# Weight low-part conversion by accumulating DMA, paired eviction in the half-split matmul, and the kernel's start-up loads and PE warm-up

A Trainium2 kernel in Tile, reviewed for correctness before it was run.

## The reference

~~~python
import math
import jax, jax.numpy as jnp
from jax import lax
import numpy as np
D_MODEL = 1024
BATCH = 1
SEQ = 512
DEPTH = 2
ATTN_WIDTH = D_MODEL // 2
RNN_WIDTH = D_MODEL - ATTN_WIDTH
DIFF_HEAD_DIM = 64
N_DIFF_HEADS = ATTN_WIDTH // (2 * DIFF_HEAD_DIM)
V_HEAD_DIM = 2 * DIFF_HEAD_DIM
ROT_DIM = DIFF_HEAD_DIM // 4
ROPE_THETA = 500000.0
LRU_BLOCK = 64
N_LRU_BLOCKS = RNN_WIDTH // LRU_BLOCK
CONV_WIDTH = 4
LRU_C = 8.0
D_FF = 4 * D_MODEL
PLE_DIM = 256
Q_BLOCK = 128
EPS = 1e-6
IN_WIDTH = 3 * ATTN_WIDTH + 2 * RNN_WIDTH
def rms_norm(x, g):
    xf = x.astype(jnp.float32)
    y = xf * lax.rsqrt(jnp.mean(xf * xf, axis=-1, keepdims=True) + EPS)
    return (y * g.astype(jnp.float32)).astype(x.dtype)
def partial_rope(x, positions):
    half = ROT_DIM // 2
    inv_freq = ROPE_THETA ** (-jnp.arange(half, dtype=jnp.float32) * 2.0 / ROT_DIM)
    ang = positions.astype(jnp.float32)[..., None] * inv_freq
    cos = jnp.cos(ang)[:, :, None, None, :]
    sin = jnp.sin(ang)[:, :, None, None, :]
    xr = x[..., :ROT_DIM].astype(jnp.float32)
    x1, x2 = xr[..., :half], xr[..., half:]
    rot = jnp.concatenate([x1 * cos - x2 * sin, x2 * cos + x1 * sin], axis=-1)
    return jnp.concatenate([rot.astype(x.dtype), x[..., ROT_DIM:]], axis=-1)
def diff_attention(q, k, v, lam):
    B, S = q.shape[0], q.shape[1]
    nb = S // Q_BLOCK
    scale = DIFF_HEAD_DIM ** -0.5
    qb = q.reshape(B, nb, Q_BLOCK, N_DIFF_HEADS, 2, DIFF_HEAD_DIM).transpose(1, 0, 2, 3, 4, 5)
    q_idx = jnp.arange(S).reshape(nb, Q_BLOCK)
    k_idx = jnp.arange(S)
    def block(args):
        q_blk, qi = args
        s = jnp.einsum('bqhcd,bkhcd->bhcqk', q_blk, k).astype(jnp.float32) * scale
        mask = qi[:, None] >= k_idx[None, :]
        s = jnp.where(mask, s, -jnp.inf)
        pr = jax.nn.softmax(s, axis=-1)
        attn = pr[:, :, 0] - lam * pr[:, :, 1]
        return jnp.einsum('bhqk,bkhe->bqhe', attn.astype(v.dtype), v)
    out = lax.map(block, (qb, q_idx))
    return out.transpose(1, 0, 2, 3, 4).reshape(B, S, N_DIFF_HEADS, V_HEAD_DIM)
def causal_depthwise_conv(x, w, b):
    y = lax.conv_general_dilated(
        x, w[:, None, :].astype(x.dtype), window_strides=(1,),
        padding=[(CONV_WIDTH - 1, 0)],
        dimension_numbers=('NWC', 'WIO', 'NWC'),
        feature_group_count=x.shape[-1])
    return y + b
def rg_lru(x, w_a, b_a, w_x, b_x, lam_param):
    B, S, _ = x.shape
    xb = x.reshape(B, S, N_LRU_BLOCKS, LRU_BLOCK)
    r = jax.nn.sigmoid((jnp.einsum('bsgi,gij->bsgj', xb, w_a).reshape(B, S, RNN_WIDTH) + b_a).astype(jnp.float32))
    i = jax.nn.sigmoid((jnp.einsum('bsgi,gij->bsgj', xb, w_x).reshape(B, S, RNN_WIDTH) + b_x).astype(jnp.float32))
    log_a = -LRU_C * r * jax.nn.softplus(-lam_param.astype(jnp.float32))
    a = jnp.exp(log_a)
    b = jnp.sqrt(-jnp.expm1(2.0 * log_a)) * (i * x.astype(jnp.float32))
    def combine(left, right):
        a_l, b_l = left
        a_r, b_r = right
        return a_l * a_r, a_r * b_l + b_r
    _, h = lax.associative_scan(combine, (a, b), axis=1)
    return h.astype(x.dtype)
def first_inputs(seed: int = 0) -> dict:
    key = jax.random.key(seed)
    ks = jax.random.split(key, 24)
    f32 = jnp.float32
    nrm = lambda k, shape, s: jax.random.normal(k, shape, f32) * s
    gain = lambda k, shape: 1.0 + 0.05 * jax.random.normal(k, shape, f32)
    a0 = jax.random.uniform(ks[15], (DEPTH, RNN_WIDTH), f32, 0.9, 0.999)
    s0 = a0 ** (1.0 / LRU_C)
    lru_lambda = jnp.log(s0) - jnp.log1p(-s0)
    positions = jnp.broadcast_to(jnp.arange(SEQ, dtype=jnp.int32)[None, :], (BATCH, SEQ))
    return {
        'x': nrm(ks[0], (BATCH, SEQ, D_MODEL), 1.0),
        'p': nrm(ks[1], (DEPTH, BATCH, SEQ, PLE_DIM), 1.0),
        'positions': positions,
        'w_in': nrm(ks[2], (DEPTH, D_MODEL, IN_WIDTH), D_MODEL ** -0.5),
        'w_out': nrm(ks[3], (DEPTH, D_MODEL, D_MODEL), D_MODEL ** -0.5),
        'g_mix': gain(ks[4], (DEPTH, D_MODEL)),
        'g_subln': gain(ks[5], (DEPTH, V_HEAD_DIM)),
        'lam_q': nrm(ks[6], (DEPTH, 2, DIFF_HEAD_DIM), 0.1),
        'lam_k': nrm(ks[7], (DEPTH, 2, DIFF_HEAD_DIM), 0.1),
        'conv_w': nrm(ks[8], (DEPTH, CONV_WIDTH, RNN_WIDTH), CONV_WIDTH ** -0.5),
        'conv_b': nrm(ks[9], (DEPTH, RNN_WIDTH), 0.01),
        'w_gate_a': nrm(ks[10], (DEPTH, N_LRU_BLOCKS, LRU_BLOCK, LRU_BLOCK), LRU_BLOCK ** -0.5),
        'b_gate_a': nrm(ks[11], (DEPTH, RNN_WIDTH), 0.01),
        'w_gate_x': nrm(ks[12], (DEPTH, N_LRU_BLOCKS, LRU_BLOCK, LRU_BLOCK), LRU_BLOCK ** -0.5),
        'b_gate_x': nrm(ks[13], (DEPTH, RNN_WIDTH), 0.01),
        'lru_lambda': lru_lambda,
        'g_mlp': gain(ks[14], (DEPTH, D_MODEL)),
        'w_mlp_in': nrm(ks[16], (DEPTH, D_MODEL, D_FF), D_MODEL ** -0.5),
        'w_mlp_out': nrm(ks[17], (DEPTH, D_FF, D_MODEL), D_FF ** -0.5),
        'g_ple': gain(ks[18], (DEPTH, D_MODEL)),
        'w_ple_gate': nrm(ks[19], (DEPTH, D_MODEL, D_MODEL), D_MODEL ** -0.5),
        'w_ple_proj': nrm(ks[20], (DEPTH, PLE_DIM, D_MODEL), PLE_DIM ** -0.5),
        'g_final': gain(ks[21], (D_MODEL,)),
    }
def first_block(x, p, positions, w_in, w_out, g_mix, g_subln, lam_q, lam_k, conv_w, conv_b,
              w_gate_a, b_gate_a, w_gate_x, b_gate_x, lru_lambda, g_mlp, w_mlp_in, w_mlp_out,
              g_ple, w_ple_gate, w_ple_proj, g_final):
    B, S, _ = x.shape
    h = x
    A, R = ATTN_WIDTH, RNN_WIDTH
    for l in range(DEPTH):
        hn = rms_norm(h, g_mix[l])
        proj = hn @ w_in[l]
        q, k, v, xr, gr = jnp.split(proj, [A, 2 * A, 3 * A, 3 * A + R], axis=-1)
        q = partial_rope(q.reshape(B, S, N_DIFF_HEADS, 2, DIFF_HEAD_DIM), positions)
        k = partial_rope(k.reshape(B, S, N_DIFF_HEADS, 2, DIFF_HEAD_DIM), positions)
        v = v.reshape(B, S, N_DIFF_HEADS, V_HEAD_DIM)
        lam_init = 0.8 - 0.6 * math.exp(-0.3 * l)
        dots = jnp.sum(lam_q[l].astype(jnp.float32) * lam_k[l].astype(jnp.float32), axis=-1)
        lam = jnp.exp(dots[0]) - jnp.exp(dots[1]) + lam_init
        o = diff_attention(q, k, v, lam)
        o = (rms_norm(o, g_subln[l]) * (1.0 - lam_init)).reshape(B, S, A)
        xc = causal_depthwise_conv(xr, conv_w[l], conv_b[l])
        y = rg_lru(xc, w_gate_a[l], b_gate_a[l], w_gate_x[l], b_gate_x[l], lru_lambda[l])
        y = y * jax.nn.gelu(gr)
        h = h + jnp.concatenate([o, y], axis=-1) @ w_out[l]
        hm = rms_norm(h, g_mlp[l])
        h = h + jnp.square(jax.nn.relu(hm @ w_mlp_in[l])) @ w_mlp_out[l]
        gate = jax.nn.sigmoid(rms_norm(h, g_ple[l]) @ w_ple_gate[l])
        h = h + gate * (p[l] @ w_ple_proj[l])
    return rms_norm(h, g_final)
CHUNK = 64
POOL_WIDTH = D_MODEL // 2
POOL_WINDOWS = (2, 4, 8, 16)
N_POOL_GROUPS = len(POOL_WINDOWS)
POOL_GROUP = POOL_WIDTH // N_POOL_GROUPS
ATTN_WIDTH_2 = D_MODEL - POOL_WIDTH
HEAD_DIM = 64
N_HEADS = ATTN_WIDTH_2 // HEAD_DIM
ROPE_DIM = HEAD_DIM // 4
IDX_HEADS = 8
IDX_DIM = 64
IDX_ROPE_DIM = IDX_DIM // 4
TOPK_MAX = 256
Q_BLOCK_2 = 64
D_FF_2 = 4 * D_MODEL
SPLITS = (POOL_WIDTH, ATTN_WIDTH_2, ATTN_WIDTH_2, ATTN_WIDTH_2, IDX_HEADS * IDX_DIM, IDX_DIM, IDX_HEADS)
IN_WIDTH_2 = sum(SPLITS)
SPLIT_POINTS = tuple(int(v) for v in np.cumsum(SPLITS)[:-1])
def rms_norm_2(x, g):
    xf = x.astype(jnp.float32)
    y = xf * lax.rsqrt(jnp.mean(xf * xf, axis=-1, keepdims=True) + EPS)
    return (y * g.astype(jnp.float32)).astype(x.dtype)
def rope_partial(x, pos, rot_dim):
    half = rot_dim // 2
    inv = ROPE_THETA ** (-jnp.arange(half, dtype=jnp.float32) / half)
    ang = pos.astype(jnp.float32)[..., None] * inv
    cos = jnp.cos(ang)[:, :, None, :]
    sin = jnp.sin(ang)[:, :, None, :]
    x1 = x[..., :half].astype(jnp.float32)
    x2 = x[..., half:rot_dim].astype(jnp.float32)
    rot = jnp.concatenate([x1 * cos - x2 * sin, x2 * cos + x1 * sin], axis=-1)
    return jnp.concatenate([rot.astype(x.dtype), x[..., rot_dim:]], axis=-1)
def pool_mixer(u, w_pool, pool_scale):
    B, S, _ = u.shape
    ug = u.reshape(B, S, N_POOL_GROUPS, POOL_GROUP)
    cs = jnp.cumsum(ug.astype(jnp.float32), axis=1)
    t = jnp.arange(S)
    outs = []
    for g, w in enumerate(POOL_WINDOWS):
        c = cs[:, :, g]
        lagged = jnp.pad(c, ((0, 0), (w, 0), (0, 0)))[:, :S]
        cnt = jnp.minimum(t + 1, w).astype(jnp.float32)[None, :, None]
        outs.append((c - lagged) / cnt - ug[:, :, g].astype(jnp.float32))
    d = jnp.stack(outs, axis=2).astype(u.dtype)
    y = jnp.einsum('bsgc,gcd->bsgd', d, w_pool)
    return y.reshape(B, S, POOL_WIDTH) * pool_scale
def dsa_attention(q, k, v, iq, ik, iw, topk):
    B, S = q.shape[0], q.shape[1]
    n_blocks = S // Q_BLOCK_2
    key_chunk = jnp.arange(S) // CHUNK
    ik32 = ik.astype(jnp.float32)
    def block(i):
        start = i * Q_BLOCK_2
        qb = lax.dynamic_slice_in_dim(q, start, Q_BLOCK_2, axis=1)
        iqb = lax.dynamic_slice_in_dim(iq, start, Q_BLOCK_2, axis=1).astype(jnp.float32)
        iwb = lax.dynamic_slice_in_dim(iw, start, Q_BLOCK_2, axis=1).astype(jnp.float32)
        q_chunk = (start + jnp.arange(Q_BLOCK_2)) // CHUNK
        allowed = key_chunk[None, :] <= q_chunk[:, None]
        logits = jnp.einsum('bqhd,bsd->bqhs', iqb, ik32) * (IDX_DIM ** -0.5)
        score = jnp.einsum('bqh,bqhs->bqs', iwb, jax.nn.relu(logits))
        score = jnp.where(allowed[None], score, -jnp.inf)
        top_val, top_idx = lax.top_k(score, topk)
        valid = jnp.isfinite(top_val)
        kg = jax.vmap(lambda kk, idx: kk[idx])(k, top_idx)
        vg = jax.vmap(lambda vv, idx: vv[idx])(v, top_idx)
        s = jnp.einsum('bqhd,bqkhd->bqhk', qb.astype(jnp.float32), kg.astype(jnp.float32)) * (HEAD_DIM ** -0.5)
        s = jnp.where(valid[:, :, None, :], s, -jnp.inf)
        p = jax.nn.softmax(s, axis=-1)
        o = jnp.einsum('bqhk,bqkhd->bqhd', p, vg.astype(jnp.float32))
        return o.astype(q.dtype)
    out = lax.map(block, jnp.arange(n_blocks))
    return jnp.transpose(out, (1, 0, 2, 3, 4)).reshape(B, S, N_HEADS * HEAD_DIM)
def second_inputs(seed: int = 0) -> dict:
    key = jax.random.key(seed)
    ks = jax.random.split(key, 12)
    f32 = jnp.float32
    def gain(k):
        return 1.0 + 0.02 * jax.random.normal(k, (DEPTH, D_MODEL), f32)
    x = jax.random.normal(ks[0], (BATCH, SEQ, D_MODEL), f32)
    positions = jnp.broadcast_to(jnp.arange(SEQ, dtype=jnp.int32)[None, :], (BATCH, SEQ)).astype(jnp.int32)
    return {
        "x": x,
        "positions": positions,
        "g_pre_mix": gain(ks[1]),
        "w_in": jax.random.normal(ks[2], (DEPTH, D_MODEL, IN_WIDTH_2), f32) * D_MODEL ** -0.5,
        "w_pool": jax.random.normal(ks[3], (DEPTH, N_POOL_GROUPS, POOL_GROUP, POOL_GROUP), f32) * POOL_GROUP ** -0.5,
        "pool_scale": 1.0 + 0.02 * jax.random.normal(ks[4], (DEPTH, POOL_WIDTH), f32),
        "w_out": jax.random.normal(ks[5], (DEPTH, D_MODEL, D_MODEL), f32) * D_MODEL ** -0.5,
        "g_post_mix": gain(ks[6]),
        "g_pre_ffn": gain(ks[7]),
        "w_ff1": jax.random.normal(ks[8], (DEPTH, D_MODEL, D_FF_2), f32) * D_MODEL ** -0.5,
        "w_ff2": jax.random.normal(ks[9], (DEPTH, D_FF_2, D_MODEL), f32) * D_FF_2 ** -0.5,
        "g_post_ffn": gain(ks[10]),
    }
def second_block(x, positions, g_pre_mix, w_in, w_pool, pool_scale, w_out, g_post_mix,
              g_pre_ffn, w_ff1, w_ff2, g_post_ffn):
    B, S, _ = x.shape
    topk = min(TOPK_MAX, S // 4)
    for l in range(DEPTH):
        h = rms_norm_2(x, g_pre_mix[l])
        proj = h @ w_in[l]
        u_pool, q, k, v, iq, ik, iw = jnp.split(proj, SPLIT_POINTS, axis=-1)
        q = rope_partial(q.reshape(B, S, N_HEADS, HEAD_DIM), positions, ROPE_DIM)
        k = rope_partial(k.reshape(B, S, N_HEADS, HEAD_DIM), positions, ROPE_DIM)
        v = v.reshape(B, S, N_HEADS, HEAD_DIM)
        iq = rope_partial(iq.reshape(B, S, IDX_HEADS, IDX_DIM), positions, IDX_ROPE_DIM)
        ik = rope_partial(ik[:, :, None, :], positions, IDX_ROPE_DIM)[:, :, 0, :]
        iw = iw * (IDX_HEADS ** -0.5)
        a_out = pool_mixer(u_pool, w_pool[l], pool_scale[l])
        b_out = dsa_attention(q, k, v, iq, ik, iw, topk)
        mix = jnp.concatenate([a_out, b_out], axis=-1) @ w_out[l]
        x = x + rms_norm_2(mix, g_post_mix[l])
        h = rms_norm_2(x, g_pre_ffn[l])
        f = jnp.square(jax.nn.relu(h @ w_ff1[l])) @ w_ff2[l]
        x = x + rms_norm_2(f, g_post_ffn[l])
    return x
def setup_inputs(seed=0):
    out = dict(first_inputs(seed))
    for name, value in second_inputs(seed + 1).items():
        if name != "x":
            out[name + "_2"] = value
    return out
def reference(
    x, p, positions, w_in, w_out, g_mix, g_subln, lam_q, lam_k, conv_w, conv_b, w_gate_a,
    b_gate_a, w_gate_x, b_gate_x, lru_lambda, g_mlp, w_mlp_in, w_mlp_out, g_ple, w_ple_gate,
    w_ple_proj, g_final, positions_2, g_pre_mix_2, w_in_2, w_pool_2, pool_scale_2, w_out_2,
    g_post_mix_2, g_pre_ffn_2, w_ff1_2, w_ff2_2, g_post_ffn_2,
):
    x = first_block(
        x, p, positions, w_in, w_out, g_mix, g_subln, lam_q, lam_k, conv_w, conv_b, w_gate_a,
        b_gate_a, w_gate_x, b_gate_x, lru_lambda, g_mlp, w_mlp_in, w_mlp_out, g_ple, w_ple_gate,
        w_ple_proj, g_final,
    )
    return second_block(
        x, positions_2, g_pre_mix_2, w_in_2, w_pool_2, pool_scale_2, w_out_2, g_post_mix_2,
        g_pre_ffn_2, w_ff1_2, w_ff2_2, g_post_ffn_2,
    )
_drawn_inputs = setup_inputs
def setup_inputs(seed=0):
    import zlib
    import numpy as np
    out = dict(_drawn_inputs(seed))
    spreads = {}
    factors = {'lam_q': 2.939,
     'b_gate_a': 47.118,
     'b_gate_x': 24.263,
     'g_ple': 4.136,
     'pool_scale_2': 3.275,
     'g_post_mix_2': 2.8,
     'g_pre_ffn_2': 3.048,
     'g_post_ffn_2': 9.744}
    for name, (base, spread) in spreads.items():
        noise = np.random.default_rng([zlib.crc32(name.encode()), seed]).standard_normal(out[name].shape)
        drawn = base * np.exp(spread * noise) if base else spread * noise
        out[name] = __import__('jax').numpy.asarray(drawn.astype(out[name].dtype))
    for name, factor in factors.items():
        out[name] = (out[name] * factor).astype(out[name].dtype)
    return out
~~~

## The kernel before

This version passed the check below.

Parts that the change does not touch are left out, as marked.

~~~python
import math
from contextlib import ExitStack
import concourse.bass as bass
import concourse.tile as tile
from concourse import mybir
from concourse._compat import with_exitstack
F32 = mybir.dt.float32
F32R = mybir.dt.float32r
I32 = mybir.dt.int32
AF = mybir.ActivationFunctionType
OP = mybir.AluOpType
D = 1024
S = 512
T = 4
DEPTH = 2
H1, E1 = 4, 128
H2, E2 = 8, 64
FF = 4096
EPS = 1e-6
TOPK = 128
THETA = 500000.0
WINDOWS = (2, 4, 8, 16)
PC = 1024
ORDER = {"w_out": (4, 5, 6, 7, 0, 1, 2, 3), "w_out_2": (2, 3, 0, 1, 4, 5, 6, 7)}
NX = 11
URGENT = 250
LD, LC, LH = 4, 3, 4
IDX_SCALE = 8 ** -0.5
ALL = slice(0, 512)
HALVES = (slice(0, 256), slice(256, 512))
NEG = -3.0e38
MARK = -3.4e38
BIG = 1.0e30
MAGIC = 12582912.0
def _param_cols():
    n = 0
    out = {}
    for name, w in (("g_mix", 16), ("g_mlp", 16), ("g_ple", 16), ("g_final", 8), ("conv_w", 32),
                    ("conv_b", 8), ("b_gate_a", 8), ("b_gate_x", 8), ("lru_lambda", 8),
                    ("g_subln", 2), ("g_pre_mix_2", 16), ("pool_scale_2", 8), ("g_post_mix_2", 16),
                    ("g_pre_ffn_2", 16), ("g_post_ffn_2", 16)):
        out[name] = (n, w)
        n += w
    return out, n
PCOLS, NPAR = _param_cols()
def _plan():
    plan = []
    def grp(name, l, n0, k0, nk, step, w):
        for k in range(k0, k0 + nk, step):
            plan.append((name, l, n0, k, step, w))
    def mlp(a, b, l):
# ... lines 52 to 66 left out
        for g in range(2):
            grp("w_ple_proj", l, g * 512, 0, 2, 2, 512)
            grp("w_ple_gate", l, g * 512, 0, 8, 2, 512)
    for l in range(DEPTH):
        for k0, nk in ((0, 4), (4, 4)) if l == 0 else [(k, 2) for k in range(0, 8, 2)]:
            for n0, w in ((0, 256), (256, 328)):
                grp("index", l, n0, k0, nk, 2, w)
        for n0 in (512, 1024, 1536):
            grp("w_in_2", l, n0, 0, 8, 2, 512)
        for n0 in (256, 0):
            grp("w_in_2", l, n0, 0, 8, 4, 256)
        for n0 in range(0, D, 512):
            grp("w_out_2", l, n0, 0, 4, 2, 512)
        for g in range(2):
            grp("w_out_2", l, g * 512, 4, 4, 2, 512)
        mlp("w_ff1_2", "w_ff2_2", l)
    return plan
PLAN = _plan()
ON_POOL = ("w_in", "index", "w_in_2", "w_out", "w_out_2")
@with_exitstack
def two_blocks_kernel(ctx: ExitStack, tc: tile.TileContext, io):
    nc = tc.nc
    V, A, G, SY = nc.vector, nc.scalar, nc.gpsimd, nc.sync
    def behind(r, last):
        tc.add_manual_dep(r.ins, last.name, mybir.DependencyInfo(
            mybir.DependencyClass.NoSync, mybir.DependencyReason.DATA), reason="issue order")
    class Lane:
        def __init__(self, eng, on=False, last=None):
            self.eng, self.on, self.last = eng, on, last
        def __getattr__(self, name):
            f = getattr(self.eng, name)
            def put(*a, **k):
                r = f(*a, **k)
                if self.on:
                    if self.last is not None:
                        behind(r, self.last)
                    self.last = r.ins
                return r
            return put
    V, PE = Lane(V), Lane(nc.tensor, True)
    PS = bass.MemoryType.PSUM
    const = ctx.enter_context(tc.tile_pool(name="const", bufs=1))
    xp = ctx.enter_context(tc.tile_pool(name="acts", bufs=1))
    pp = ctx.enter_context(tc.tile_pool(name="psT", bufs=1, space=PS))
# ... lines 111 to 114 left out
    class Tags:
        def __init__(self, pool, **tags):
            self.pool, self.tags = pool, tags
        def __call__(self, tag, dt=None, shape=None):
            sh, d, n = self.tags[tag]
            return self.pool.tile(shape or sh, dt or d, name=nm(tag), tag=tag, bufs=n)
    C512 = [128, 512]
    P = Tags(xp, X=([128, 2, 512], F32R, NX), raw=([128, PC], F32, 2), wh=([128, PC], F32R, 4),
# ... lines 123 to 127 left out
    def bank():
        return banks_("B")
    st = {"i": 0, "ld": 0, "cv": 0}
    raws, his, los, keep = {}, {}, {}, {}
    where, n1, n2 = {}, 0, 0
    for i, e in enumerate(PLAN):
        if e[0] == "index":
            where[i] = io["wx"][n2][:, :e[4] * e[5]]
            n2 += 1
        else:
            where[i] = io["w"][n1]
            n1 += 1
    def w_load():
        i = st["ld"]
        st["ld"] += 1
        n = PLAN[i][4] * PLAN[i][5]
        raws[i] = P("raw")
        SY.dma_start(raws[i][:, :n], where[i])
    def w_conv():
        i = st["cv"]
        st["cv"] += 1
        n = PLAN[i][4] * PLAN[i][5]
        r = raws.pop(i)
        h_, l_ = keep[PLAN[i]]() if PLAN[i] in keep else (P("wh"), P("wl"))
        if i == 0:
            for a in range(0, n, n // 2):
                b = slice(a, a + n // 2)
                A.activation(h_[:, b], r[:, b], AF.Copy)
                V.tensor_sub(l_[:, b], r[:, b], h_[:, b].bitcast(F32))
            his[i], los[i] = h_, l_
            return
        g = A.activation(h_[:, :n], r[:, :n], AF.Copy)
        if "bcast" in st:
            behind(g, st["bcast"].ins)
        if PLAN[i][0] in ON_POOL and PLAN[i][0] != "index" and PLAN[i] not in keep and i > 3:
            g = A.activation(l_[:, :n], r[:, :n], AF.Copy, scale=-1.0)
            if "bcast" in st:
                behind(g, st["bcast"].ins)
            G.dma_start(l_[:, :n], where[i], accum_op=OP.add)
        elif PLAN[i][0] in ON_POOL and PLAN[i][:2] != ("index", 0) or PLAN[i][0] == "w_ff1_2" and PLAN[i][2] == 0:
            for a in range(0, n, n // 2):
                b = slice(a, a + n // 2)
                g = G.tensor_sub(l_[:, b], r[:, b], h_[:, b].bitcast(F32))
                if "rsqrt" in st:
                    behind(g, st["rsqrt"].ins)
        else:
            V.tensor_sub(l_[:, :n], r[:, :n], h_[:, :n].bitcast(F32))
        his[i], los[i] = h_, l_
    def w_ahead(n=0):
        i = st["i"] + n
        while st["cv"] < len(PLAN) and (st["cv"] <= i + LC or st["cv"] <= i + LH and PLAN[st["cv"]] in keep):
            if st["ld"] <= st["cv"]:
                w_load()
            w_conv()
            if st["ld"] < min(st["cv"] + LD - LC, len(PLAN)):
                w_load()
    def take(e):
        i = st["i"]
        assert PLAN[i] == e, (PLAN[i], e)
        w_ahead()
        st["i"] += 1
        n, w = e[4] * e[5], e[5]
        return (his.pop(i)[:, :n].rearrange("p (k c) -> p k c", c=w),
                los.pop(i)[:, :n].rearrange("p (k c) -> p k c", c=w))
    def gemm_t(X, name, l, n0, k0, nk, banks, evict, w=512, fine=False):
        step = min(PC // w, nk)
        for kp in range(k0, k0 + nk, step):
            wh, wl = take((name, l, n0, kp, step, w))
            for k2 in range(step):
                k = kp - k0 + k2
                for c in range(w // 128):
                    cs = slice(c * 128, c * 128 + 128)
                    o = banks[c]
                    PE.matmul(o, wh[:, k2, cs], X[k][:, 0], start=k == 0, stop=False)
                    PE.matmul(o, wh[:, k2, cs], X[k][:, 1], start=False, stop=False)
                    PE.matmul(o, wl[:, k2, cs], X[k][:, 0], start=False, stop=k == nk - 1)
                    if (fine or w == 256) and (k < nk - 1 or c < w // 128 - 1):
                        yield
                if not fine and w != 256 and k < nk - 1:
                    yield
        for c in range(w // 128):
            evict(c, banks[c])
        yield
    def gemm_h(X, name, l, cols, k0, nk, split, evict, hooks):
        bk = {}
        def piece(ws, n0, kp, hf):
            for i in hf:
                if (i, n0) not in bk:
                    bk[i, n0] = [bank() for _ in range(2)]
            for k2 in range(2):
                k = kp - k0 + k2
                for c in range(4):
                    cs = slice(c * 128, c * 128 + 128)
                    for i in hf:
                        o = bk[i, n0][c // 2][:, c % 2 * 256:c % 2 * 256 + 256]
                        x = X[k][:, :, HALVES[i]]
                        a = dict(skip_group_check=True)
                        PE.matmul(o, ws[0][:, k2, cs], x[:, 0], start=k == 0 and c % 2 == 0, stop=False, **a)
                        PE.matmul(o, ws[0][:, k2, cs], x[:, 1], start=False, stop=False, **a)
                        PE.matmul(o, ws[1][:, k2, cs], x[:, 0], start=False, stop=k == nk - 1 and c % 2 == 1, **a)
                if len(hf) == 1:
                    for at, f in hooks:
                        if at == (i, seen[i]):
                            f()
                    seen[i] += 1
        seen = [0, 0]
        for n0 in cols:
            for kp in range(k0, k0 + split, 2):
                piece(take((name, l, n0, kp, 2, 512)), n0, kp, (0, 1))
        kept = {}
        for i in range(2):
            for n0 in cols:
                for kp in range(k0 + split, k0 + nk, 2):
                    if i == 0:
                        kept[n0, kp] = take((name, l, n0, kp, 2, 512))
                    piece(kept[n0, kp], n0, kp, (i,))
                for c in range(4):
                    evict(n0 // 128 + c, bk[i, n0][c // 2][:, c % 2 * 256:c % 2 * 256 + 256], HALVES[i])
    def keep_in(F, name, l, n0, ks):
        for k in ks:
            keep[name, l, n0, k, 2, 512] = lambda: [F("F").rearrange("p a b -> p (a b)") for _ in range(2)]
    def gemm_n(X, name, l, n0, w, outs, evict, toks=range(4), got=None, pack=False):
        for kp in range(0, 8, 2):
            e = (name, l, n0, kp, 2, w)
            wh, wl = take(e) if got is None or e not in got else got[e]
            if got is not None:
                got[e] = wh, wl
            for k2 in range(2):
                k = kp + k2
                for t in toks:
                    ts = slice(t * 128, t * 128 + 128)
                    st_ = dict(start=k == 0 and not (pack and t % 2), skip_group_check=pack)
                    PE.matmul(outs[t], X[k][:, 0, ts], wh[:, k2, :], stop=False, **st_)
                    st_["start"] = False
                    PE.matmul(outs[t], X[k][:, 0, ts], wl[:, k2, :], stop=False, **st_)
                    PE.matmul(outs[t], X[k][:, 1, ts], wh[:, k2, :], stop=k == 7 and not (pack and t % 2 == 0), **st_)
                    if k < 7 or t != toks[-1]:
                        yield
        for t in toks:
            evict(t, outs[t])
        yield
    def run(g, n=10 ** 9, at=None):
        for i in range(n):
            if next(g, g) is g:
                return
            if at and i in at:
                at[i]()
    def weave(acts, g, n):
        done = 0
        for i, f in enumerate(acts):
            f()
            want = (i + 1) * n // len(acts)
            run(g, want - done)
            done = want
        run(g)
    par = const.tile([128, NPAR], F32, name="par")
    h = [const.tile([128, S], F32, name=f"h{k}") for k in range(8)]
    for k in range(8):
        SY.dma_start(h[k], io["xT"][:, k, :])
        if k == 0:
            SY.dma_start(par, io["par"])
        if k in (0, 3):
            w_load()
    def col(name, l, i, n=1):
        o, w = PCOLS[name]
        per = w // DEPTH if name != "g_final" else 0
        return par[:, o + l * per + i:o + l * per + i + n]
    ones = const.tile([128, 1], F32, name="ones")
    V.memset(ones, 1.0)
    A.activation(const.tile([128, 1], F32, name="warm"), ones, AF.Copy)
    ident = const.tile([128, 128], F32, name="ident")
    jp = const.tile([128, 128], F32, name="jp")
    G.iota(jp, pattern=[[1, 128]], base=0, channel_multiplier=-1, allow_small_or_imprecise_dtypes=True)
    V.tensor_scalar(ident, jp, 0.0, None, op0=OP.is_equal)
    def split(dst, src, scale=None):
        if scale is None:
            A.activation(dst[:, 0, :], src, AF.Copy)
            V.tensor_sub(dst[:, 1, :], src, dst[:, 0, :].bitcast(F32))
        else:
            A.activation(dst[:, 0, :], src, AF.Copy, scale=scale)
            V.scalar_tensor_tensor(dst[:, 1, :], src, scale, dst[:, 0, :].bitcast(F32), op0=OP.mult,
                                   op1=OP.subtract)
    nhalf = const.tile([128, 4], F32, name="nhalf")
    G.memset(nhalf, -0.5)
    def rsqrt(y, v):
        st["rsqrt"] = G.tensor_tensor(y, v, nhalf[:, :y.shape[-1]], op=OP.pow)
    class Stat:
        def __init__(self, tmp):
            self.acc, self.seen, self.tmp = P("acc"), set(), tmp
        def add(self, src, ts=ALL, scale=1.0, eng=V):
            if not self.seen.issuperset(range(ts.start, ts.stop, 256)):
                self.seen.update(range(ts.start, ts.stop, 256))
                A.activation(self.acc[:, ts], src, AF.Square, scale=scale)
            else:
                q_ = self.tmp()
                A.activation(q_[:, ts], src, AF.Square, scale=scale)
                eng.tensor_add(self.acc[:, ts], self.acc[:, ts], q_[:, ts])
        def mean(self, ts=ALL, eps=EPS, scale=1.0 / D):
            n = (ts.stop - ts.start) // 128
            p_ = bank()
            for t in range(n):
                a_ = ts.start + t * 128
                PE.matmul(p_[:, t:t + 1], self.acc[:, a_:a_ + 128], ones, start=True, stop=True)
            v_ = P("v4")
            if isinstance(eps, float):
                V.tensor_scalar(v_[:, :n], p_[:, :n], scale, eps, op0=OP.mult, op1=OP.add)
            else:
                st["mean"] = V.scalar_tensor_tensor(v_[:, :n], p_[:, :n], scale, eps, op0=OP.mult, op1=OP.add)
            return v_[:, :n]
    def bcast(s_, b_):
        n = s_.shape[-1]
        p_ = bank()
        for t in range(n):
            PE.transpose(p_[:, t * 128:t * 128 + 128], s_[:, t:t + 1].to_broadcast([128, 128]), ident)
        with tc.high_priority(URGENT):
            st["bcast"] = A.activation(b_, p_[:, :n * 128], AF.Copy)
        return b_
    X = [None] * 8
    with tc.tile_pool(name="start", bufs=1) as sp:
        sq0 = Tags(sp, q=(C512, F32, 2))
        st0 = Stat(lambda: sq0("q"))
        for k in range(8):
            X[k] = P("X")
            split(X[k], h[k], col("g_mix", 0, k))
            if k == 0:
                w_conv()
# ... lines 354 to 356 left out
    cbias = const.tile([128, 512], F32, name="cbias")
    kbias = const.tile([128, 128], F32, name="kbias")
    rcnt = const.tile([128, 16], F32, name="rcnt")
    posi = const.tile([128, 8], I32, name="posi")
    SY.dma_start(posi, io["pos"])
    cosd = const.tile([128, 8, 16], F32, name="cosd")
    sind = const.tile([128, 8, 16], F32, name="sind")
    c8 = const.tile([128, 2, 8], F32, name="c8")
    hb = const.tile([128, 2, 8], F32, name="hb")
    nlam = const.tile([128, 2], F32, name="nlam")
    gsub = const.tile([128, 2], F32, name="gsub")
    gff = const.tile([128, 8], F32, name="gff")
    def constants(room):
        A = Lane(nc.scalar, True, st["bcast"].ins)
        used = [0]
        def part(*sh):
            a, n = used[0], math.prod(sh)
            used[0] += n
            r = room[:, a:a + n]
            return r if len(sh) == 1 else r.rearrange("p (a b) -> p a b", b=sh[1])
        G.memset(cbias[:, :384], 0.0)
        V.tensor_scalar(cbias[:, 384:], jp, 0.0, BIG, op0=OP.is_gt, op1=OP.mult)
        G.memset(kbias, 0.0)
        G.memset(kbias[:64, 64:], BIG)
        G.iota(rcnt, pattern=[[1, 16]], base=1, channel_multiplier=0, allow_small_or_imprecise_dtypes=True)
        V.reciprocal(rcnt, rcnt)
        lamb = par[:, PCOLS["lru_lambda"][0]:PCOLS["lru_lambda"][0] + 8]
# ... lines 384 to 413 left out
        for which in range(2):
            add = 0.25 if which else 0.0
            V.tensor_scalar(n_, ang, 1.0 / (2 * math.pi), add, op0=OP.mult, op1=OP.add)
            V.tensor_scalar(n_, n_, MAGIC, None, op0=OP.add)
# ... lines 418 to 423 left out
            V.tensor_scalar(r_, r_, PIF, -PIF, op0=OP.min, op1=OP.max)
            o_ = cosd if which else sind
            A.activation(o_[:, :, 8:16], r_, AF.Sin)
            if which:
                V.tensor_copy(o_[:, :, 0:8], o_[:, :, 8:16])
            else:
                V.tensor_scalar(o_[:, :, 0:8], o_[:, :, 8:16], -1.0, None, op0=OP.mult)
        lq = part(4, 64)
        lk = part(4, 64)
        for t_, n in ((lq, "lamq"), (lk, "lamk")):
            SY.dma_start(t_.rearrange("p a b -> p (a b)"),
                         bass.AP(tensor=io[n].tensor, offset=io[n].offset, ap=[[0, 128], [1, 256]]))
        V.tensor_mul(lq, lq, lk)
# ... lines 437 to 445 left out
    def by(n):
        def dec(f):
            def g_(*a):
                with tc.high_priority(n):
                    return f(*a)
            return g_
        return dec
    urgent = by(URGENT)
    def mlp(F, X, mid, a_name, b_name, l, evict, hooks=None):
        def bk():
            return [bank() for _ in range(4)]
        for half in range(2):
            Fs = {}
            def ev(c, p_, ts, g):
                n = ts.stop - ts.start
                r_, f_ = F("r"), F("f")
                A.activation(r_[:, :n], p_, AF.Relu)
                V.tensor_mul(f_[:, :n], r_[:, :n], r_[:, :n])
                if g * 4 + c not in Fs:
                    Fs[g * 4 + c] = F("F")
                split(Fs[g * 4 + c][:, :, ts], f_[:, :n])
            for g in range(4):
                n0 = half * 2048 + g * 512
                if hooks and n0 == 0:
                    gemm_h(X, a_name, l, (0,), 0, 8, 0, lambda c, p_, ts: ev(c, p_, ts, 0), hooks[0])
                else:
                    run(gemm_t(X, a_name, l, n0, 0, 8, bk(), lambda c, p_, g=g: ev(c, p_, ALL, g)),
                        at=mid if half == 0 and g == 2 else None)
            if hooks and half == 1:
                keep_in(F, b_name, l, 512, range(24, 32, 2))
            for g in range(2):
                if hooks and half == 1 and g == 1:
                    gemm_h(Fs, b_name, l, (512,), 16, 16, 8,
                           lambda c, p_, ts: evict(1, c, p_, ts), hooks[1])
                else:
                    run(gemm_t(Fs, b_name, l, g * 512, half * 16, 16, bk(),
                               lambda c, p_, g=g, half=half: evict(half, g * 4 + c, p_, ALL)))
    def stacks(M, p_):
        a_, b_ = M("qs"), M("qs")
        A.activation(a_[:64], p_[:64], AF.Copy)
        A.activation(b_[64:], p_[64:], AF.Copy)
        V.tensor_sub(a_[64:], p_[:64], a_[:64].bitcast(F32))
        V.tensor_sub(b_[:64], p_[64:], b_[64:].bitcast(F32))
        return a_, b_
    def twice(d_, src, c0):
        for t in range(T):
            G.tensor_copy(d_[:, t * 128:t * 128 + 128].rearrange("p (a e) -> p a e", e=64),
                          src[t][:, None, c0:c0 + 64].to_broadcast([128, 2, 64]))
        return d_
    def dups(M, d_):
        p_ = bank()
        for t in range(T):
            PE.transpose(p_[:, t * 128:t * 128 + 128], d_[:, t * 128:t * 128 + 128], ident)
        t_ = M("ks")
        A.activation(t_[:, 0], p_, AF.Copy)
        V.tensor_sub(t_[:, 1], p_, t_[:, 0].bitcast(F32))
        return t_
    def tpose4(src, c0):
        p_ = bank()
        for t in range(T):
            PE.transpose(p_[:, t * 128:t * 128 + 128], src[t][:, c0:c0 + 128], ident)
        return p_
    def rope(eng, M, x, t, nh, set_):
# ... lines 509 to 516 left out
    def scores(p_, qs, ks, t, **kw):
        m = max(t * 128 + 128, 256)
        q_ = qs[:, t * 128:t * 128 + 128]
        PE.matmul(p_[:, :m], q_, ks[:, 0, :m], start=kw.pop("start", True), stop=False, **kw)
        PE.matmul(p_[:, :m], q_, ks[:, 1, :m], start=False, stop=True, **kw)
        return p_
    def soft(M, p_, n, bias, sums):
# ... lines 524 to 537 left out
    def lru_gates(M, l, c, x_, wg):
        tg = []
        i4 = l * 4 + c
        for i in range(2):
            p_ = bank()
            PE.matmul(p_, wg[:, i * 4 + c, :], x_, start=True, stop=True)
            t_ = M("rn")
            A.activation(t_, p_, AF.Tanh, scale=0.5, bias=hb[:, i, i4:i4 + 1])
# ... lines 546 to 561 left out
    def mix1(l, X, fac):
        C = [None] * 8
# ... lines 564 to 569 left out
        with tc.tile_pool(name=nm("mx"), bufs=1) as mp:
            M = Tags(mp, qk=([128, 1024], F32, 4), vv=([128, 4, 2, 128], F32R, 4), sb=(C512, F32, 1),
                     xe=([128, 516], F32, 5), rn=(C512, F32, 8), hs=(C512, F32, 4), qs=(C512, F32R, 4),
                     ks=([128, 2, 512], F32R, 4), pt=([128, 2, 512], F32R, 2), on=([128, 4, 128], F32, 2))
            wg = M("pt", F32).rearrange("p a b -> p (a b)").rearrange("p (a b) -> p a b", b=128)
            SY.dma_start(wg.rearrange("p a b -> p (a b)"), io["gates"][l])
            sb = M("sb")
            xr, hs, vv = [], [], []
# ... lines 578 to 764 left out
    def block1(l, X, fac, last):
        C = mix1(l, X, fac)
        X2, X3, X4 = [None] * 8, [None] * 8, [None] * 8
        with tc.tile_pool(name=nm("pp"), bufs=1) as ppool:
            Q = Tags(ppool, p=(C512, F32, 2), P=([128, 2, 512], F32R, 2))
# ... lines 770 to 775 left out
            with tc.tile_pool(name=nm("ff"), bufs=1) as fp:
                F = Tags(fp, F=([128, 2, 512], F32R, 16), r=(C512, F32, 3), f=(C512, F32, 3), q=(C512, F32, 2),
# ... lines 778 to 802 left out
            with tc.tile_pool(name=nm("pl"), bufs=1) as lp:
                L = Tags(lp, prj=(C512, F32, 8), t=(C512, F32, 3),
# ... lines 805 to 857 left out
    def mix2(l, X, fac, ahead):
        C = [None] * 8
# ... lines 860 to 868 left out
        with tc.tile_pool(name=nm("mx"), bufs=1) as mp:
            M = Tags(mp, qk=([128, 1024], F32, 4), vv=([128, 8, 2, 64], F32R, 4), sb=(C512, F32, 1),
# ... lines 871 to 929 left out
            def four(n0, ev):
                return gemm_n(X, "w_in_2", l, n0, 512, [bank() for _ in range(4)], ev)
            def index(n0, w, ev, ts=range(4), got=None):
                return gemm_n(X, "index", l, n0, w, {t: bank()[:, :w] for t in ts}, ev, ts, got)
            if ahead is None:
# ... lines 935 to 1027 left out
            def fill():
                for half in (1, 0):
                    g = gemm_t(X, "w_in_2", l, 256 * half, 0, 8, [bank() for _ in range(2)], ev_u(half), w=256)
                    for i, _ in enumerate(g):
                        yield
                        if half == 0 and i in (8, 14):
                            pool_out(i // 6 + 1)
                for q_ in range(2):
                    g = gemm_t(Cp, "w_out_2", l, 512 * q_, 0, 4, [bank() for _ in range(4)], ev_part(q_), fine=True)
                    for i, _ in enumerate(g):
                        yield
                        if q_ == 0 and i in (3, 6):
                            pool_out(i // 3 - 1)
            sc, es, pts, pos_, ots = {}, {}, {}, {}, {}
# ... lines 1042 to 1044 left out
            def sof(i):
# ... lines 1046 to 1051 left out
                es[i] = e
                for _ in range(min(len(later), 3)):
                    behind(later.pop(0)(), r.ins)
            def ptr(i):
# ... lines 1056 to 1059 left out
                for b in range(t + 1):
                    PE.transpose(p_[:, b * 128:b * 128 + 128], e[:, b * 128:b * 128 + 128], ident)
                if t % 2 == 0:
                    pt = M("pt")
# ... lines 1064 to 1070 left out
            def pv(i):
# ... lines 1072 to 1076 left out
                for b in range(t + 1):
                    for k in range(2):
                        PE.matmul(po[:, t * 128 - 128:t * 128 + 128],
                                  vv[b][:, hd].rearrange("p a b -> p (a b)"), pt[:, k, b, :],
                                  start=b == 0 and k == 0, stop=b == t and k == 1)
                if t == 3:
                    j, c = divmod(hd, 2)
# ... lines 1084 to 1089 left out
                    if c == 1:
                        C[4 + j] = P("X")
                        split(C[4 + j], ots.pop(j))
            n = H2 * T
            acts = [lambda: None] * 3
            def act(f, *a):
                acts.append(lambda: f(*a))
            for j in range(-2, n + 1):
# ... lines 1098 to 1103 left out
                if 0 <= j < n:
                    act(urgent(ptr), j)
                if 0 <= j - 1 < n and j % 2 == 0:
                    act(urgent(pv), j - 1)
                if nx and r in (1, 2):
                    act(prep_d, m + 1, r - 1)
                if nx and r == 2:
                    act(urgent(prep_q), m + 1)
                if nx and r == 3:
                    act(urgent(prep_k), m + 1, 0)
                if nx and r == 4:
                    act(urgent(prep_k), m + 1, 1)
            weave(acts, fill(), 66)
        return C[4:8], part
    def block2(l, X, fac, ahead, last):
        C, part = mix2(l, X, fac, ahead)
        X2, X4 = [None] * 8, [None] * 8
        with tc.tile_pool(name=nm("ff"), bufs=1) as fp:
            F = Tags(fp, F=([128, 2, 512], F32R, 16), r=(C512, F32, 3), f=(C512, F32, 3), q=(C512, F32, 2),
                     sb=(C512, F32, 1), fo=(C512, F32, 8), X=([128, 2, 512], F32R, 1))
            def post_norm(mix, gname, nxt, ts, sb_, ks, pool=()):
                def add(k):
                    (G if k in pool else V).tensor_add(h[k][:, ts], h[k][:, ts], mix[k][:, ts])
                    nxt(k, ts)
                late = []
# ... lines 1129 to 1139 left out
            def nxt2(k, ts):
                if X2[k] is None:
                    X2[k] = (F if k > 6 else P)("X")
                split(X2[k][:, :, ts], h[k][:, ts], col("g_pre_ffn_2", l, k))
                st2.add(h[k][:, ts], ts, eng=G)
            @urgent
            def ev_o(k, p_, ts):
                V.tensor_add(mix[k][:, ts], p_, part[ts.start // 256][k // 4][:, k % 4 * 256:k % 4 * 256 + 256])
                stm.add(mix[k][:, ts], ts)
            so = {}
            @urgent
            def mean_o(ts):
                so[ts.start] = P("rs")
                rsqrt(so[ts.start][:, 0:2], stm.mean(ts))
            def norm_o(i, *ks, first=False):
                if first:
                    bcast(so[256 * i][:, 0:2], sb_[:, HALVES[i]])
                post_norm(mix, "g_post_mix_2", nxt2, HALVES[i], sb_, ks)
            keep_in(F, "w_out_2", l, 0, (4, 6))
            keep_in(F, "w_out_2", l, 512, (4, 6))
            keep_in(F, "w_ff1_2", l, 0, range(0, 8, 2))
            def o(i, *ks, **a):
                return lambda: norm_o(i, *ks, **a)
            def f(i, *ks, **a):
                return lambda: norm_f(i, *ks, **a)
            gemm_h(C, "w_out_2", l, (0, 512), 4, 4, 0, ev_o, [
                ((1, 2), lambda: mean_o(HALVES[0])), ((1, 4), o(0, first=True)),
                ((1, 5), o(0, 0)), ((1, 6), o(0, 1)), ((1, 7), o(0, 2))])
            fo = [F("fo") for _ in range(8)]
            stf = Stat(lambda: F("q"))
            e2 = P("v4")
            st4 = Stat(lambda: F("q")) if not last else None
            sf_ = F("sb")
            def nxt4(k, ts):
                if last:
                    SY.dma_start(io["out"][:, k, ts], h[k][:, ts])
                    return
                if X4[k] is None:
                    X4[k] = P("X")
                split(X4[k][:, :, ts], h[k][:, ts], col("g_pre_mix_2", l + 1, k))
                st4.add(h[k][:, ts], ts, eng=G)
            @urgent
            def ev_f(half, k, p_, ts):
                if half == 0:
                    A.activation(fo[k], p_, AF.Copy)
                    return
# ... lines 1186 to 1189 left out
            def mean_f(ts):
                vf = stf.mean(ts, eps=e2[:, ts.start // 128:ts.stop // 128])
                vfs[ts.start] = P("rs")
                rsqrt(vfs[ts.start][:, 0:2], vf)
            def norm_f(i, *ks, first=False, pool=()):
                if first:
                    bcast(vfs[256 * i][:, 0:2], sf_[:, HALVES[i]])
                post_norm(fo, "g_post_ffn_2", nxt4, HALVES[i], sf_, ks, pool)
            @urgent
            def mean_2():
                m2 = st2.mean()
                V.scalar_tensor_tensor(e2, m2, EPS, m2, op0=OP.mult, op1=OP.mult)
            if not last:
                for k in range(0, 8, 2):
                    keep["index", l + 1, 0, k, 2, 256] = lambda k=k: (
                        lambda t: (t[:, 0:512], t[:, 512:1024]))(P("wh" if k % 4 else "wl"))
                    if k:
                        keep["index", l + 1, 256, k, 2, 328] = lambda: [
                            F("F").rearrange("p a b -> p (a b)") for _ in range(2)]
            mlp(F, X2, {1: mean_2}, "w_ff1_2", "w_ff2_2", l, ev_f, ([
                ((0, 0), o(0, 3)), ((0, 1), o(0, 4)), ((0, 2), o(0, 5)), ((0, 3), o(0, 6)), ((0, 4), o(0, 7)),
                ((0, 3), lambda: mean_o(HALVES[1])), ((0, 5), o(1, first=True)),
                ((0, 6), o(1, 0)), ((0, 7), o(1, 1, 2)),
                ((1, 1), o(1, 3, 4)), ((1, 3), o(1, 5, 6)), ((1, 5), o(1, 7))], [
                ((1, 1), lambda: mean_f(HALVES[0])), ((1, 3), f(0, first=True)),
                ((1, 4), f(0, 0)), ((1, 5), f(0, 1, 2)), ((1, 7), f(0, 3))]))
            ahead = None
            if last:
                mean_f(HALVES[1])
                V.on, V.last = True, st["mean"].ins
                norm_f(0, 4, 5, 6, 7, pool=(4, 5))
                norm_f(1, *range(8), first=True, pool=(0, 2, 4))
            else:
                ahead = [], {}
                got = {}
                def index(i):
                    ts = (2 * i, 2 * i + 1)
                    ahead[0].append(bank())
                    for t in ts:
                        ahead[1][t] = bank()[:, :328]
                    ga, gb = (gemm_n(X4, "index", l + 1, n0, w, o, lambda t, p_: None, ts, got, pack=n0 == 0)
                              for n0, w, o in ((0, 256, {t: ahead[0][i][:, t % 2 * 256:t % 2 * 256 + 256] for t in ts}),
                                               (256, 328, ahead[1])))
                    for _ in range(4):
                        for g in ga, gb:
                            for _ in range(4):
                                next(g, None)
                                yield
                g, done = index(0), [0]
                for n, do in ((8, f(0, 4, 5)), (14, lambda: mean_f(HALVES[1])), (16, f(0, 6, 7)),
                              (22, f(1, first=True)), (28, f(1, 0)), (32, f(1, 1, 2))):
                    run(g, n - done[0])
                    done[0] = n
                    do()
                run(g)
                run(index(1), at={7: f(1, 3, 4), 15: f(1, 5, 6), 23: f(1, 7)})
        def fac(ts):
            n = (ts.stop - ts.start) // 128
# ... lines 1248 to 1256 left out
PIF = 3.1415925
INVF = [1.0, 0.1939227432012558, 0.03760603070259094, 0.007292664609849453, 0.0014142135623842478,
         0.00027424818836152554, 5.3182957344688475e-05, 1.0313385246263351e-05]
def layout(inp):
    import numpy as np
    def f(n):
        return np.asarray(inp[n])
    w1, w2 = [], []
    for name, l, n0, k0, nk, w in PLAN:
        if name == "index":
            a = f("w_in_2")[l][:, np.r_[2560:2624, 2048:2560, 2624:2632]]
        else:
            a = f(name)[l]
        rows = [ORDER[name][k] if name in ORDER else k for k in range(k0, k0 + nk)]
        a = np.stack([a[r * 128:r * 128 + 128, n0:n0 + w] for r in rows], axis=1).reshape(128, nk * w)
        if name == "index":
            a = np.pad(a, ((0, 0), (0, 656 - nk * w)))
        (w2 if name == "index" else w1).append(a)
    cols = []
    for name, (o, w) in PCOLS.items():
        a = f(name)
        if name == "conv_w":
            c = a.reshape(DEPTH, 4, 4, 128).transpose(3, 0, 1, 2).reshape(128, w)
        else:
            c = a.reshape(w, 128).T
        cols.append(c)
    gates = np.zeros((DEPTH, 128, 8, 128), np.float32)
    for i, name in enumerate(("w_gate_a", "w_gate_x")):
# ... lines 1285 to 1291 left out
    return {
        "xT": c(f("x")[0].T.reshape(8, 128, S).transpose(1, 0, 2)),
        "pT": c(f("p")[:, 0].transpose(0, 2, 1).reshape(DEPTH, 2, 128, S).transpose(0, 2, 1, 3)),
        "pos": c(pos),
        "par": c(np.concatenate(cols, axis=1)),
        "gates": gates.reshape(DEPTH, 128, 1024),
        "wpool": c(f("w_pool_2").transpose(0, 2, 1, 3)),
# ... lines 1299 to 1303 left out
def kernel(**inputs):
# ... lines 1305 to 1311 left out
    for name, a in arrays.items():
        io[name] = nc.dram_tensor(f"in_{name}", a.shape, mybir.dt.from_np(a.dtype), kind="ExternalInput").ap()
    io["out"] = nc.dram_tensor("out_0", (128, 8, S), F32, kind="ExternalOutput").ap()
# ... lines 1315 to 1320 left out
~~~

## The change

The change moves more of the high/low weight split off VectorE and GpSimd. For further weight blocks, ScalarE writes the negated rounded copy and an accumulating DMA adds the original from DRAM. The last column group of `gemm_h` is finished two chunks at a time, so that the first bank is evicted while the second is still accumulating. At start-up the first weight block is loaded in two halves between the `h` loads, and a few zero matmuls keep TensorE busy. The remaining `w_out_2` blocks now stay in the ordinary `wh`/`wl` ring instead of tiles from the FFN pool.

~~~diff
--- before.py
+++ after.py
@@ -22,8 +22,9 @@
 WINDOWS = (2, 4, 8, 16)
 PC = 1024
 ORDER = {"w_out": (4, 5, 6, 7, 0, 1, 2, 3), "w_out_2": (2, 3, 0, 1, 4, 5, 6, 7)}
 NX = 11
+NZ = 4
 URGENT = 250
 LD, LC, LH = 4, 3, 4
 IDX_SCALE = 8 ** -0.5
 ALL = slice(0, 512)
@@ -81,8 +82,9 @@
             grp("w_out_2", l, g * 512, 4, 4, 2, 512)
         mlp("w_ff1_2", "w_ff2_2", l)
     return plan
 PLAN = _plan()
+BY_DMA = [e for e in PLAN if e[0] == "w_ff1_2" and e[2] in (0, 512) or e[0] == "w_ff2_2" and e[2] == 512 and e[3] >= 24]
 ON_POOL = ("w_in", "index", "w_in_2", "w_out", "w_out_2")
 @with_exitstack
 def two_blocks_kernel(ctx: ExitStack, tc: tile.TileContext, io):
     nc = tc.nc
@@ -158,14 +160,15 @@
             return
         g = A.activation(h_[:, :n], r[:, :n], AF.Copy)
         if "bcast" in st:
             behind(g, st["bcast"].ins)
-        if PLAN[i][0] in ON_POOL and PLAN[i][0] != "index" and PLAN[i] not in keep and i > 3:
+        if (PLAN[i][0] in ON_POOL and PLAN[i][0] != "index" and i > 3
+                and PLAN[i][:4] != ("w_in_2", 0, 512, 0)) or PLAN[i] in BY_DMA:
             g = A.activation(l_[:, :n], r[:, :n], AF.Copy, scale=-1.0)
             if "bcast" in st:
                 behind(g, st["bcast"].ins)
             G.dma_start(l_[:, :n], where[i], accum_op=OP.add)
-        elif PLAN[i][0] in ON_POOL and PLAN[i][:2] != ("index", 0) or PLAN[i][0] == "w_ff1_2" and PLAN[i][2] == 0:
+        elif PLAN[i][0] == "index" and PLAN[i][1] == 1 or i <= 3:
             for a in range(0, n, n // 2):
                 b = slice(a, a + n // 2)
                 g = G.tensor_sub(l_[:, b], r[:, b], h_[:, b].bitcast(F32))
                 if "rsqrt" in st:
@@ -207,26 +210,26 @@
                     yield
         for c in range(w // 128):
             evict(c, banks[c])
         yield
-    def gemm_h(X, name, l, cols, k0, nk, split, evict, hooks):
+    def gemm_h(X, name, l, cols, k0, nk, split, evict, hooks, pairs=False):
         bk = {}
-        def piece(ws, n0, kp, hf):
+        def piece(ws, n0, kp, hf, chunks=range(4)):
             for i in hf:
                 if (i, n0) not in bk:
                     bk[i, n0] = [bank() for _ in range(2)]
             for k2 in range(2):
                 k = kp - k0 + k2
-                for c in range(4):
+                for c in chunks:
                     cs = slice(c * 128, c * 128 + 128)
                     for i in hf:
                         o = bk[i, n0][c // 2][:, c % 2 * 256:c % 2 * 256 + 256]
                         x = X[k][:, :, HALVES[i]]
                         a = dict(skip_group_check=True)
                         PE.matmul(o, ws[0][:, k2, cs], x[:, 0], start=k == 0 and c % 2 == 0, stop=False, **a)
                         PE.matmul(o, ws[0][:, k2, cs], x[:, 1], start=False, stop=False, **a)
                         PE.matmul(o, ws[1][:, k2, cs], x[:, 0], start=False, stop=k == nk - 1 and c % 2 == 1, **a)
-                if len(hf) == 1:
+                if len(hf) == 1 and (len(chunks) == 4 or k2):
                     for at, f in hooks:
                         if at == (i, seen[i]):
                             f()
                     seen[i] += 1
@@ -236,14 +239,15 @@
                 piece(take((name, l, n0, kp, 2, 512)), n0, kp, (0, 1))
         kept = {}
         for i in range(2):
             for n0 in cols:
-                for kp in range(k0 + split, k0 + nk, 2):
-                    if i == 0:
-                        kept[n0, kp] = take((name, l, n0, kp, 2, 512))
-                    piece(kept[n0, kp], n0, kp, (i,))
-                for c in range(4):
-                    evict(n0 // 128 + c, bk[i, n0][c // 2][:, c % 2 * 256:c % 2 * 256 + 256], HALVES[i])
+                for cc in (range(0, 2), range(2, 4)) if pairs and n0 == cols[-1] else (range(4),):
+                    for kp in range(k0 + split, k0 + nk, 2):
+                        if i == 0 and (n0, kp) not in kept:
+                            kept[n0, kp] = take((name, l, n0, kp, 2, 512))
+                        piece(kept[n0, kp], n0, kp, (i,), cc)
+                    for c in cc:
+                        evict(n0 // 128 + c, bk[i, n0][c // 2][:, c % 2 * 256:c % 2 * 256 + 256], HALVES[i])
     def keep_in(F, name, l, n0, ks):
         for k in ks:
             keep[name, l, n0, k, 2, 512] = lambda: [F("F").rearrange("p a b -> p (a b)") for _ in range(2)]
     def gemm_n(X, name, l, n0, w, outs, evict, toks=range(4), got=None, pack=False):
@@ -281,21 +285,32 @@
             done = want
         run(g)
     par = const.tile([128, NPAR], F32, name="par")
     h = [const.tile([128, S], F32, name=f"h{k}") for k in range(8)]
+    first = P("raw")
+    raws[0] = first
+    st["ld"] = 1
     for k in range(8):
+        if k < 2:
+            SY.dma_start(first[:, 512 * k:512 * k + 512], where[0][:, 512 * k:512 * k + 512])
         SY.dma_start(h[k], io["xT"][:, k, :])
         if k == 0:
             SY.dma_start(par, io["par"])
-        if k in (0, 3):
+        if k == 3:
             w_load()
     def col(name, l, i, n=1):
         o, w = PCOLS[name]
         per = w // DEPTH if name != "g_final" else 0
         return par[:, o + l * per + i:o + l * per + i + n]
     ones = const.tile([128, 1], F32, name="ones")
     V.memset(ones, 1.0)
     A.activation(const.tile([128, 1], F32, name="warm"), ones, AF.Copy)
+    with tc.tile_pool(name="zeros", bufs=1) as zp:
+        zs = zp.tile([128, 512], F32, name="zs")
+        V.memset(zs, 0.0)
+        b_ = bank()
+        for i in range(NZ):
+            PE.matmul(b_, zs[:, :128], zs, start=True, stop=True)
     ident = const.tile([128, 128], F32, name="ident")
     jp = const.tile([128, 128], F32, name="jp")
     G.iota(jp, pattern=[[1, 128]], base=0, channel_multiplier=-1, allow_small_or_imprecise_dtypes=True)
     V.tensor_scalar(ident, jp, 0.0, None, op0=OP.is_equal)
@@ -475,9 +490,9 @@
                 keep_in(F, b_name, l, 512, range(24, 32, 2))
             for g in range(2):
                 if hooks and half == 1 and g == 1:
                     gemm_h(Fs, b_name, l, (512,), 16, 16, 8,
-                           lambda c, p_, ts: evict(1, c, p_, ts), hooks[1])
+                           lambda c, p_, ts: evict(1, c, p_, ts), hooks[1], pairs=True)
                 else:
                     run(gemm_t(Fs, b_name, l, g * 512, half * 16, 16, bk(),
                                lambda c, p_, g=g, half=half: evict(half, g * 4 + c, p_, ALL)))
     def stacks(M, p_):
@@ -1154,18 +1169,16 @@
             def norm_o(i, *ks, first=False):
                 if first:
                     bcast(so[256 * i][:, 0:2], sb_[:, HALVES[i]])
                 post_norm(mix, "g_post_mix_2", nxt2, HALVES[i], sb_, ks)
-            keep_in(F, "w_out_2", l, 0, (4, 6))
-            keep_in(F, "w_out_2", l, 512, (4, 6))
             keep_in(F, "w_ff1_2", l, 0, range(0, 8, 2))
             def o(i, *ks, **a):
                 return lambda: norm_o(i, *ks, **a)
             def f(i, *ks, **a):
                 return lambda: norm_f(i, *ks, **a)
             gemm_h(C, "w_out_2", l, (0, 512), 4, 4, 0, ev_o, [
                 ((1, 2), lambda: mean_o(HALVES[0])), ((1, 4), o(0, first=True)),
-                ((1, 5), o(0, 0)), ((1, 6), o(0, 1)), ((1, 7), o(0, 2))])
+                ((1, 5), o(0, 0)), ((1, 6), o(0, 1)), ((1, 7), o(0, 2))], pairs=True)
             fo = [F("fo") for _ in range(8)]
             stf = Stat(lambda: F("q"))
             e2 = P("v4")
             st4 = Stat(lambda: F("q")) if not last else None
~~~

## The check

The check is the build for the chip, then a run in the instruction-level simulator with its race detector on. The run must end, and the outputs must be finite and agree with the reference within bounds. The ways it can end:

A. it passes
B. a data race: two accesses to the same memory (SBUF, PSUM or DRAM) that nothing orders, a PSUM bank conflict among them
C. a semaphore race: a wait that different increments can meet, or an increment or clear that is not ordered with a wait and can change what the wait sees
D. deadlock or hang: instructions wait on each other for ever, whether the build finds the cycle, the simulator stops, or the run times out
E. NaN or inf turns up in an output or on the way
F. wrong values: finite, but they differ from the reference by more than the check allows
G. a read of memory that was never written or still holds another tile's data, or an access out of bounds
H. the build refuses the kernel: no space, an operand or instruction that the hardware rules do not allow, or a check of the builder such as low-precision accumulation
I. the chip stops the program with an error

## The review, before the run

**Weight ring without `keep_in` for `w_out_2`.** This place deserves the least trust.
- `gemm_h(C, "w_out_2", ...)` holds four weight blocks through both halves, and `wh` has 4 slots. The count of `wl` is in a part left out; 4 is assumed.
- At the last take in `fill()`, block (512,2), `LC = 3` has already converted (0,4), (0,6) and (512,4) into the ring. That happens before the old `keep_in` lines ran, so only (512,6) ever reached `F`.
- Now (512,6) takes the slot of (512,2), whose matmuls come earlier in code. The ring is then exactly full.
- The next four blocks are `w_ff1_2` at n0=0, which still have `keep_in`, so they go to `F`. The next ring request is `w_ff1_2` (512,0), made at the second take of the MLP. By then both halves of the `w_out_2` product have been issued. No cycle.
- `F` has 16 slots. Eight hold the kept weights, where ten were used before, so pressure falls.

**Accumulating DMA.**
- The low part is first written by `A.activation(l_..., scale=-1.0)` and then `G.dma_start(l_, where[i], accum_op=OP.add)`. Both name the same tile, so Tile orders them, and it orders PE's read after the DMA.
- Rounding is symmetric, so the sum is w − h, as on the existing path. It is issued from GpSimd, which accumulation requires.
- The DMA reads DRAM, not `raw`, so `raw` is free after the two ScalarE reads.
- For `w_ff2_2` k≥24, the `F` slots come from `Fs[0..7]`, freed by the split pieces. Those pieces need only weights 16–22, which are in the ring. The extra `behind` edge points at an earlier `bcast`.
- Branches: `i == 0` returns early, `i` 1–3 and `index` of layer 1 stay on GpSimd, and `("w_in_2", 0, 512, 0)` falls to VectorE. Every block gets exactly one low-part writer.

**Pairs in `gemm_h`.**
- Bank `c // 2` holds chunks 0,1 or 2,3, so a pair is exactly one bank. `start=k == 0 and c % 2 == 0` still clears the bank once. The odd chunk's first matmul finds clear bits and overwrites. The k order is unchanged.
- With `split=8`, the first eight k cover all four chunks, and the pairs then run k=8..15 without another start.
- Eviction of a pair follows the last matmul of its bank, while PE moves to the other bank.
- Hook counts for `w_out_2`: n0=0 gives seen 0–3. n0=512 gives two blocks × two pairs, each counted once at `k2` = 1, so 4–7. Hooks (1,4)–(1,7) all fire, and `X2[0..2]` exist before the MLP.
- Hook counts for the MLP output: 4 × 2 = 8, as before.
- `(n0, kp) not in kept` prevents a second take.
- The kept `F` weights now live into the second pair of half 1. The waiting `index` blocks of the next layer are consumed only after this product, so the later release delays but cannot block.

**Half-0 statistics.** All eight half-0 evictions precede `mean_o(HALVES[0])` and `mean_f(HALVES[0])`. Half-1 evictions touch other columns of `acc` and `mix`.

**Start-up.**
- `raws[0] = first` with `st["ld"] = 1`, then one `w_load()`, gives two loads in two `raw` slots, as before. The two 512-column DMAs cover all 1024 columns and match the halves converted in `w_conv`.
- The zero matmuls read a memset tile and write a whole fp32 bank (N=512) with start and stop. The result is never read. Closing the pool frees 2 KiB per partition; later users wait on the PE reads.

**Numerics.** Summation orders, including the squared sums feeding the norms, are unchanged, and the index weights of both layers keep their route. Top-k selection should not move.

**Remaining doubt.** The hidden `wl` and bank counts.

Chances: A 82%, B 3%, C 1%, D 5%, E 1%, F 3%, G 2%, H 3%, I 0%.

Forecast: A

## The result

The version passed the check. It also gave the right result on a Trainium2 chip.

## Which parts matter

Each of these was run through the same check:

- the change without its part at lines 240 to 286 (from `for kp in range(k0 + split, k0 + nk, 2):`) of the kernel before: passed the check
- the change without its part at lines 289 to 298 (from `if k in (0, 3):`) of the kernel before: passed the check

## Why

The full version passed, and so did two versions with a part left out. Those two runs cover `gemm_h` and the start-up. The weight routes and the removed `keep_in` lines rest on the full run and on the code.

**Weight ring.** At the take of `w_out_2` (512,2) in `fill()`, `st["cv"] <= i + LC` with `LC = 3` has already converted (0,4), (0,6) and (512,4). The two removed `keep_in` lines therefore redirected only (512,6). That block now takes the slot of (512,2), whose matmuls come earlier in the code.
- The next four blocks, `w_ff1_2` at n0=0, go to `F`.
- The next ring request is (512,0), made at the MLP's second take, after both halves of the product are written.
- Four blocks fill the four `wh` slots. A fifth block of the same product, held through both halves in the ring, would have been a slip: its conversion would wait for a slot whose last reader is a half-1 piece, and in PE's fixed order that piece comes after the half-0 piece that needs the conversion. Not run.

**Accumulating DMA.** `A.activation(l_[:, :n], r[:, :n], AF.Copy, scale=-1.0)` and then `G.dma_start(l_[:, :n], where[i], accum_op=OP.add)` both name the low-part tile, so Tile orders write, accumulate and matmul read. The result is w − h. The branches give each block exactly one route to its low part. Dropping `scale=-1.0` would have left w + h, finite and wrong. Not run.

**F slots.** Each half makes 16 `Fs` tiles in 16 slots.
- The eight kept `w_ff1_2` tiles go free after the MLP's first `gemm_h`.
- The eight kept `w_ff2_2` tiles wait for `Fs[0..7]`, which are last read by the split pieces. Those pieces use blocks 16 to 22, which are in the ring.

**Pairs.** `bk[i, n0][c // 2]` puts chunks 0,1 in one bank and 2,3 in the other, so each pair is one bank. `start=k == 0 and c % 2 == 0` clears that bank's written-bits once, and the odd chunk then overwrites.
- With a start on both chunks, the second clear would make the first chunk's next matmul overwrite its partial sum, as the Trainium skill's "PSUM — Partial Sum Buffer" page describes. Not run.
- `(n0, kp) not in kept` stops a second `take`, which would trip the assert on `PLAN[i]`.
- `len(chunks) == 4 or k2` counts 4 + 4 in `w_out_2` and 8 in the MLP output, so hooks (1,4) to (1,7) still fire. Counting only four-chunk pieces would leave `X2[0]` as `None` at the MLP. Not run.

**The partial runs.** By the hunk line numbers, the part at 240 to 286 holds the pair loop and the early load of block 0. Without it the plain loop runs and block 0 is loaded once, at `k == 3`. It passed.

The part at 289 to 298 appears to hold the old load condition and the zero matmuls. Without it, `first` stays and `w_load()` runs at k = 0 and k = 3. That makes three loads for two `raw` slots, where the third waits for block 0's conversion. It passed too. Neither the pairing nor the exact number of early loads is thus needed for correctness.

**Not settled.** No run leaves out `BY_DMA` or restores the `keep_in` lines alone. The `wl` count and the bank count are in parts left out. No bitwise comparison of the low parts by the two routes is shown.

## On a chip

The version also gave the right result on a Trainium2 chip, so little stays open for this input. A simulator pass alone would leave open the timing of the accumulating DMAs: the Trainium skill's "DMA: Bandwidth & Descriptors" page says that an accumulate reads its destination and writes it later with nothing holding the bytes in between, so correctness rests on the waits around `l_`.

## The review in hindsight

The forecast was right. The step that decided it was the count under `LC = 3`: only (512,6) had ever gone to `F`, so removing the two `keep_in` lines adds one block to a ring that then holds exactly four. The hook count, "each counted once at `k2` = 1, so 4–7", closed the other place where a wrong number would have broken the build.

There is one small gap. "`F` has 16 slots. Eight hold the kept weights, where ten were used before, so pressure falls" compares with the old version but does not count the full demand. `Fs[g * 4 + c]` makes 16 tiles per half, so with eight kept ones 24 requests meet 16 slots, and what matters is which readers free a slot first. The review did work that out for the `w_ff2_2` blocks with k≥24, but not for `w_ff1_2` at n0=0.

On the start-up, "two loads in two `raw` slots, as before" is correct but stronger than needed. By the line numbers, the partial runs had one and three early loads, and both passed.

## What to carry to other kernels

When a change moves weights from a separate pool back into a ring, count which blocks the look-ahead has already placed at that point, then find the last reader that frees each slot. When a loop over output chunks is cut in two, check that each cut is a whole PSUM bank, that the start flag still comes once per bank, and that every counter the hooks compare with still reaches the same values. When a subtraction becomes a negated copy plus an accumulating DMA, check that each block takes exactly one route to its low part and that the DMA is ordered on both sides.
